# A change to a kernel

A Trainium2 kernel in raw Bass for eight cores. Each change is traced through the code before it is run; then its result is given, and at the end why.

## The inputs

From the reference program:

~~~python
D_MODEL = 1024
BATCH = 16
SEQ = 2048
DEPTH = 4
D_FF = 2816
FFN_RES_WEIGHT = 0.5
CONV_A_CH = 512
CONV_A_WIDTH = 31
CONV_B_CH = 512
CONV_B_WIDTH = 3
NSA_HEADS = 16
NSA_KV_GROUPS = 1
NSA_HEADS_PER_GROUP = NSA_HEADS // NSA_KV_GROUPS
HEAD_DIM = 64
CMP_BLOCK = 32
CMP_STRIDE = 16
CMP_HIDDEN = 128
SLC_BLOCK = 64
SLC_TOPK = 16
WINDOW = 512
Q_BLOCK = 128
POOL_WINDOWS = (2, 4, 8, 16)
POOL_GROUP_CH = 64
POOL_CH = len(POOL_WINDOWS) * POOL_GROUP_CH
REL_BUCKETS = 32
REL_MAX_DIST = 128
DN_ALPHA = (2 * DEPTH) ** 0.25
DN_BETA = (8 * DEPTH) ** -0.25
N_EVEN = (DEPTH + 1) // 2
N_ODD = DEPTH // 2
EVEN_IN = 2 * CONV_A_CH + 3 * CONV_B_CH
EVEN_OUT = CONV_A_CH + CONV_B_CH
NSA_Q = NSA_HEADS * HEAD_DIM
KV_W = NSA_KV_GROUPS * HEAD_DIM
NSA_GATES = 3 * NSA_HEADS
ODD_IN = NSA_Q + 6 * KV_W + NSA_GATES + POOL_CH
ODD_OUT = NSA_Q + POOL_CH
NEG_INF = -1e30
FORCE = 1e30
kernel_name = 'hybrid_conv_nsa_pool_macaron'
def setup_inputs(seed: int = 0) -> dict:
    key = jax.random.key(seed)
    keys = iter(jax.random.split(key, 40))
    def nrm(shape, scale):
        return jax.random.normal(next(keys), shape, jnp.float32) * scale
    D = D_MODEL
    return {
        'x': nrm((BATCH, SEQ, D), 1.0),
        'c': nrm((BATCH, D), 1.0),
        'ada_w': nrm((DEPTH, D, 9 * D), 0.2 * D ** -0.5),
        'ada_b': nrm((DEPTH, 9 * D), 0.02),
        'ln_g': 1.0 + nrm((DEPTH, 3, D), 0.02),
        'ln_b': nrm((DEPTH, 3, D), 0.02),
        'ffn_w_gate': nrm((DEPTH, 2, D, D_FF), D ** -0.5),
        'ffn_w_up': nrm((DEPTH, 2, D, D_FF), D ** -0.5),
        'ffn_w_down': nrm((DEPTH, 2, D_FF, D), DN_BETA * D_FF ** -0.5),
        'ev_w_in': nrm((N_EVEN, D, EVEN_IN), D ** -0.5),
        'ev_conv_a_w': nrm((N_EVEN, CONV_A_WIDTH, CONV_A_CH), CONV_A_WIDTH ** -0.5),
        'ev_conv_a_b': nrm((N_EVEN, CONV_A_CH), 0.02),
        'ev_norm_a_g': 1.0 + nrm((N_EVEN, CONV_A_CH), 0.02),
        'ev_norm_a_b': nrm((N_EVEN, CONV_A_CH), 0.02),
        'ev_conv_b_w': nrm((N_EVEN, CONV_B_WIDTH, CONV_B_CH), CONV_B_WIDTH ** -0.5),
        'ev_w_out': nrm((N_EVEN, EVEN_OUT, D), DN_BETA * EVEN_OUT ** -0.5),
        'od_w_in': nrm((N_ODD, D, ODD_IN), D ** -0.5),
        'od_cmp_pe_k': nrm((N_ODD, CMP_BLOCK, HEAD_DIM), 0.1),
        'od_cmp_pe_v': nrm((N_ODD, CMP_BLOCK, HEAD_DIM), 0.1),
        'od_cmp_w1_k': nrm((N_ODD, CMP_BLOCK * HEAD_DIM, CMP_HIDDEN), (CMP_BLOCK * HEAD_DIM) ** -0.5),
        'od_cmp_w2_k': nrm((N_ODD, CMP_HIDDEN, HEAD_DIM), CMP_HIDDEN ** -0.5),
        'od_cmp_w1_v': nrm((N_ODD, CMP_BLOCK * HEAD_DIM, CMP_HIDDEN), (CMP_BLOCK * HEAD_DIM) ** -0.5),
        'od_cmp_w2_v': nrm((N_ODD, CMP_HIDDEN, HEAD_DIM), CMP_HIDDEN ** -0.5),
        'od_pool_w': nrm((N_ODD, len(POOL_WINDOWS), POOL_GROUP_CH, POOL_GROUP_CH), POOL_GROUP_CH ** -0.5),
        'od_pool_scale': 1.0 + nrm((N_ODD, POOL_CH), 0.1),
        'od_w_out': nrm((N_ODD, ODD_OUT, D), DN_BETA * ODD_OUT ** -0.5),
        'rel_bias': nrm((REL_BUCKETS, NSA_HEADS), 0.5),
    }
~~~

## The kernel

This version passes the check below. Parts that the changes do not touch are left out, as marked.

~~~python
import heapq
import math
import numpy as np
import concourse.bass as bass
import concourse.mybir as mybir
from concourse.bass_utils import run_bass_kernel_spmd
F32 = mybir.dt.float32
BF16 = mybir.dt.bfloat16
AF = mybir.ActivationFunctionType
ALU = mybir.AluOpType
AX = mybir.AxisListType
D = 1024
S = 2048
NT = S // 128
DFF = 2816
NJ = DFF // 128
DEPTH = 4
NST = 3 * DEPTH
# ... lines 19 to 40 left out
        self.eng, self.fns, self.dur, self.prio, self.preds, self.nbytes = eng, fns, dur, prio, preds, nbytes
        self.cost = 1.0
class Prog:
# ... lines 44 to 52 left out
        self.ops = []
# ... lines 54 to 57 left out
        self.psum = nc.alloc_psum_tensor("psum", [128, 4096], F32)
    def _handle(self, space, name, shape, dt, off):
        key = (space, off, tuple(shape), str(dt))
# ... lines 61 to 70 left out
    def tile(self, name, shape, dt, off, space="sb"):
        n = int(np.prod(shape[1:])) * (2 if dt == BF16 else 4)
        h = self._handle(space, name, shape, dt, off)
        lo, hi = off, off + n
        deps, keep = set(), []
        for t in self.live[space]:
            segs, hit = [], False
            for a, b in t.segs:
                if a < hi and lo < b:
                    hit = True
                    if a < lo:
                        segs.append((a, lo))
                    if hi < b:
                        segs.append((hi, b))
                else:
                    segs.append((a, b))
            if hit:
                deps |= t.frontier()
                t.segs = segs
                t.dead = True
            if t.segs:
                keep.append(t)
        t = Tile(h, deps, [(lo, hi)])
        keep.append(t)
        self.live[space] = keep
        return t
# ... lines 97 to 101 left out
    def op(self, eng, dur, fns, r=(), w=(), prio=None, after=(), nbytes=0):
# ... lines 103 to 143 left out
    def dma(self, q, out, in_, nbytes, r=(), w=(), prio=None, after=(), transpose=False, cost=1.0, **kw):
        if transpose:
            f = lambda e: e.dma_start_transpose(out=out, in_=in_)
        else:
            f = lambda e: e.dma_start(out=out, in_=in_, **kw)
        i = self.op(q, 4.1e-6 * nbytes if transpose else 0.0, f, r, w, prio, after, nbytes)
        self.ops[i].cost = cost
        return i
# ... lines 152 to 161 left out
    def schedule(self):
        ops = self.ops
# ... lines 164 to 179 left out
        while True:
# ... lines 181 to 193 left out
            while f and f[0][0] <= best:
                _, i = heapq.heappop(f)
                heapq.heappush(rd, (ops[i].prio, i))
            _, i = heapq.heappop(rd)
# ... lines 198 to 220 left out
    def emit(self):
        nc, ops = self.nc, self.ops
        E = {"pe": nc.tensor, "act": nc.scalar, "dve": nc.vector, "pool": nc.gpsimd, "sp": nc.sync}
        sems, idx = [], {}
        for e in ("pe", "act", "dve", "pool"):
            idx[e] = len(sems)
            sems.append(nc.alloc_semaphore("s_" + e))
        base = {}
        for q, n in self.NSLOT.items():
            base[q] = len(sems)
            for j in range(n):
                sems.append(nc.alloc_semaphore("d_%s%d" % (q, j)))
# ... lines 233 to 235 left out
        last = [None] * n
# ... lines 237 to 239 left out
        for i in self.order:
            o = ops[i]
            e, eng = o.eng, E[o.eng]
# ... lines 243 to 261 left out
            for _, p in need:
                q = ops[p]
                if sn[q.slot] < q.cnt:
                    waits.append((q.slot, q.cnt))
                    np.maximum(sn, q.vc, out=sn)
            for s, c in waits[:0:-1]:
                eng.wait_ge(sems[s], c)
# ... lines 269 to 296 left out
class Ring:
    def __init__(self, P, name, shape, dt, off, n, space="sb"):
        self.P, self.name, self.shape, self.dt, self.n, self.space = P, name, shape, dt, n, space
        size = int(np.prod(shape[1:])) * (2 if dt == BF16 else 4)
        size = (size + 31) // 32 * 32
        self.offs = [off + i * size for i in range(n)] if not isinstance(off, (list, tuple)) else list(off)
        self.n = len(self.offs)
        self.i = 0
    def next(self):
        o = self.offs[self.i]
# ... lines 307 to 312 stand in the diff
            [(1, 0, 0), (1, 0, 1), (1, 2, 0), (1, 2, 1)]]
for _p in range(1, 6):
    for _k in (1, 0, 2):
        MODBANKS.append([(2 * _p + q // 2, _k, q % 2) for q in range(4)])
class Build:
    def __init__(self, stages=NST):
        self.nstages = stages
        nc = self.nc = bass.Bass("TRN2", target_bir_lowering=False)
        self.P = Prog(nc)
        self.inputs()
        self.common()
        self.gate = ()
        self.prologue()
        self.marks = []
        for s in range(stages):
            l, sub = divmod(s, 3)
# ... lines 329 to 338 left out
        return self.nc.dram_tensor(name, list(shape), F32, kind="ExternalInput").ap()
    def dint(self, name, shape, dt=F32):
        return self.P.dram(self.nc.dram_tensor(name, list(shape), dt, kind="Internal").ap())
    def mm(self, mms, r, w, dur=None, prio=None, after=(), part=0):
        if part and len(mms) > part:
            for i in range(0, len(mms), part):
                m = mms[i:i + part]
                self.mm(m, r, w, dur and dur * len(m) / len(mms), prio, after)
            return self.lastpe
        fns = []
        tot = 0.0
        for (o, l, rh, st, sp) in mms:
            fns.append(lambda e, o=o, l=l, rh=rh, st=st, sp=sp: e.matmul(o, l, rh, start=st, stop=sp, skip_group_check=True))
        if dur is None:
            n = 1
            for d in mms[0][2].shape[1:]:
                n *= d
            dur = len(mms) * max((n + 5) / 2400.0, 0.025)
        self.lastpe = self.P.op("pe", dur, fns, r, w, prio, after)
        return self.lastpe
# ... lines 359 to 365 left out
    def tt(self, out, in0, in1, op, r, w, n, eng="dve", rate=None, prio=None):
        rate = rate or (1.06e-3 if eng == "dve" else 2.2e-3)
        return self.P.op(eng, 0.15 + n * rate, lambda e: e.tensor_tensor(out=out, in0=in0, in1=in1, op=op), r, w, prio)
    def ts(self, out, in0, s1, s2, op0, op1, r, w, n, eng="dve", rate=1.06e-3, prio=None):
        if op1 is None:
            f = lambda e: e.tensor_scalar(out=out, in0=in0, scalar1=s1, scalar2=None, op0=op0)
        else:
            f = lambda e: e.tensor_scalar(out=out, in0=in0, scalar1=s1, scalar2=s2, op0=op0, op1=op1)
        return self.P.op(eng, 0.15 + n * rate, f, r, w, prio)
    def stt(self, out, in0, sc, in1, op0, op1, r, w, n, eng="dve", prio=None):
        return self.P.op(eng, 0.16 + n * 1.09e-3 + (1.1e-3 * n if eng == "pool" else 0), lambda e: e.scalar_tensor_tensor(out=out, in0=in0, scalar=sc, in1=in1, op0=op0, op1=op1), r, w, prio)
    def cp(self, out, in_, r, w, n, eng="dve", rate=1.1e-3, prio=None):
        if eng == "act":
            return self.P.op("act", 0.172 + n * 0.833e-3, lambda e: e.copy(out=out, in_=in_), r, w, prio)
        return self.P.op(eng, 0.15 + n * rate, lambda e: e.tensor_copy(out=out, in_=in_), r, w, prio)
    def ms(self, ap, val, w, eng="pool", n=64):
        return self.P.op(eng, 0.1 + n * 1e-3, lambda e: e.memset(ap, val), (), w)
    def bank(self, b, n=1):
        return self.P.tile("ps", (128, 512 * n), F32, b * 2048, "ps")
    def inputs(self):
        d = self.din
        self.x_d = d("x", (2, S, D))
# ... lines 388 to 392 left out
        self.wgu_d = d("wgu", (8, NJ, 128, 2048))
# ... lines 394 to 418 left out
        self.tabM_t = nc.dram_tensor("tabM", [16, 128, 384], BF16, kind="Internal")
        self.tabM = self.P.dram(self.tabM_t.ap())
        self.out = self.P.dram(nc.dram_tensor("out", [2, S, D], F32, kind="ExternalOutput").ap())
# ... lines 422 to 428 stand in the diff
        o = BASE + 161792
        self.xin = Ring(P, "xin", (128, D), F32, o, 3); o += 3 * 4096
        self.zr = Ring(P, "z", (128, D), F32, o, 3); o += 3 * 4096
        self.hbr = Ring(P, "hb", (128, D), BF16, o, 2); o += 2 * 2048
        self.vo = {}
        for n in ("G", "A1", "A0", "lg", "lb"):
            self.vo[n] = o
# ... lines 436 to 440 left out
        self.smtop = o
# ... lines 442 to 461 stand in the diff
        return c
    def mod_g(self, bank, psb):
        ps = psb()
        yield from self.mod_mms(bank, ps)
        c = self.mod_load(bank)
        self.tt(c[:, 0:512], ps[:, 0:512], c[:, 0:512], ALU.add, [ps, c], [c], 512)
# ... lines 468 to 493 stand in the diff
        P.dma("sp", x[0:33, 0:16], self.rbx_d[:, :], 2112, w=[(x, 0)])
        P.dma("sp", x[0:33, 16:400], self.ohp_d[:, :], 50688, w=[(x, 1)])
        for h8 in range(2):
            r = self.xin.next()
            rb = r[0:33, :].rearrange("p (h n) -> p h n", h=8)
            self.cp(rb, x[0:33, h8 * 8:h8 * 8 + 8].unsqueeze(2).to_broadcast([33, 8, 128]), [x], [r], 1024)
            for h in range(0, 8, 2):
                t = self.hbr.next()
                for i in range(2):
                    ps = psb()
                    self.mm([(ps[:, 0:384], rb[:, h + i, :], x[0:33, 16:400], True, True)], [r, x], [ps], dur=0.7)
                    self.cp(t[:, i * 384:(i + 1) * 384], ps[:, 0:384], [ps], [(t, i)], 384, "act")
                h0 = h8 * 8 + h
                P.dma("sp", self.tabM[h0:h0 + 2].rearrange("h p n -> p h n"), t[:, 0:768].rearrange("p (h n) -> p h n", h=2), 128 * 1536,
                      r=[t], w=[(self.tabM, h0)])
        yield
    def prologue(self):
        P = self.P
        cT = self.P.tile("cT", (128, 8, 2), F32, BASE + 59392)
        zpad = P.tile("zpad", (128, 4, 32), BF16, BASE + 59392 + 64)
        P.dma("sp", cT[:], self.cT_d.rearrange("(k p) b -> p k b", p=128), 8192, w=[cT])
        self.ms(self.condT[:], 0.0, [self.condT], "dve")
        self.act(self.condT[:, :, 0:2], cT[:], AF.Silu, [cT], [self.condT], 16)
        self.ms(zpad[:], 0.0, [zpad], "pool", 128)
# ... lines 518 to 545 stand in the diff
            t = self.P.tile("v" + n, (128, D), F32, self.vo[n])
            self.P.dma("sp", t[:], self.vecd[s, ty, b:b + 1, :].to_broadcast([128, D]), 128 * 4096,
                       r=[(self.vecd, (s, ty, 0)), (self.vecd, (s, ty, 1))], w=[t])
            v[n] = t
        return v
    def wo_load(self, s, b, wo, src, n):
        g = self.vecs(s, b, ("G",), (0,))["G"]
        for c in range(n):
# ... lines 554 to 567 stand in the diff
        P = self.P
        gt = b * NT + t
        rows = slice(t * 128, (t + 1) * 128)
        x = self.xin.next()
        src = self.x_d[b, rows, :] if s == 0 else self.xs[b, rows, :]
        P.dma("sp", x[:], src, 128 * 4096, r=[(self.xs, gt)], w=[x])
        z = self.zr.next()
        sm = self.sm.next()
        acc = (lambda k: dict(accum_out=sm[:, k:k + 1])) if norm == "act" else (lambda k: {})
        for h in range(2):
            hs = slice(h * 512, (h + 1) * 512)
# ... lines 579 to 590 left out
        if norm == "act":
# ... lines 592 to 596 left out
            self.tt(sm[:, 2:3], sm[:, 6:7], sm[:, 5:6], ALU.subtract, [(sm, 5), (sm, 6)], [(sm, 1)], 1)
# ... lines 598 to 601 left out
            P.op("dve", 0.2, lambda e: e.bn_aggr(out=sm[:, 0:2], in_=st[:].rearrange("p (a c) -> p a c", a=2)), [st], [(sm, 0)])
            P.op("dve", 0.15, lambda e: e.tensor_scalar_add(out=sm[:, 2:3], in0=sm[:, 1:2], scalar1=EPS), [(sm, 0)], [(sm, 1)])
# ... lines 604 to 614 stand in the diff
                self.stt(hb[:, h], z[:, h], rs, v["A0"][:, h], ALU.mult, ALU.add, [(z, i), (sm, 2), v["A0"]], [(hb, i)], D // parts)
            P.dma("sp", self.hs[(s + 1) % 2][b, rows, :], hb[:], 128 * 2048, r=[hb], w=[(self.hs[(s + 1) % 2], gt)])
        for i, h in enumerate(hf):
            self.stt(x[:, h], x[:, h], rs, v["lb"][:, h], ALU.mult, ALU.add, [(x, i), (sm, 2), v["lb"]], [(x, i)], D // parts)
        if last:
# ... lines 620 to 627 stand in the diff
        P = self.P
        fi = 2 * l + f
# ... lines 630 to 642 stand in the diff
        NA = 18
        wd = None
        for blk in range(4):
            b = blk // 2
            if blk % 2 == 0:
# ... lines 648 to 659 stand in the diff
                if k not in ats:
                    ats[k] = P.tile("act", (128, {0: 12, 12: NA - 12, NA: NJ - NA}[k], 1024), BF16, ACT_O + k * 2048)
                return ats[k], j - k
# ... lines 663 to 670 stand in the diff
                for u in range(2):
                    for q in range(2):
# ... lines 673 to 679 stand in the diff
                    sg = sgr.next()
                    self.act(sg[:], pss[0, q][:], AF.Silu, [pss[0, q]], [sg], 512)
                    self.tt(ta[:, ja, q * 512:(q + 1) * 512], sg[:], pss[1, q][:], ALU.mult, [sg, pss[1, q]], [(ta, (ja, q))], 512)
                if blk == 0 and j in (6, 9, 12, 15):
                    if wd is None:
                        wd = P.tile("wd", (128, NJ, D), BF16, WD_O)
                    c0 = (j - 6) * 2
                    c1 = min(NJ, c0 + 6)
                    P.dma("pool", wd[:, c0:c1, :], self.w_down[l, f, c0 * 128:c1 * 128, :].rearrange("(c p) d -> p c d", p=128),
# ... lines 689 to 702 stand in the diff
                if j >= 1:
                    while mods and next(mods[0], 1) == 1:
                        mods.pop(0)
            for mg in mods:
# ... lines 707 to 713 stand in the diff
                    for c0 in range(0, NJ, 6):
                        c1 = min(NJ, c0 + 6)
                        self.mm([(y[:], at(j)[0][:, at(j)[1], t * 128:(t + 1) * 128], wd[:, j, h * 512:(h + 1) * 512], j == 0, j == NJ - 1) for j in range(c0, c1)],
                                [(at(j)[0], (at(j)[1], t // 4)) for j in range(c0, c1)] + [(wd, c0)], [y])
                    return y
                self.ln_tail(s, b, t0 + t, yfn, v)
    def wcast(self, fi, j):
        if fi < 8 and j < NJ:
            wb = self.wb[fi % 2]
            self.P.dma("pool", wb[j], self.wgu_d[fi, j], 128 * 8192, w=[(wb, j)], after=self.gate)
    def even(self, s, jl):
        P = self.P
        P.boost = 0
        o = BASE
        hTr = Ring(P, "hTe", (128, 8, 512), BF16, o, 2); o += 16384
# ... lines 729 to 763 left out
        for gg in (1, 0, 3, 4, 2):
# ... lines 765 to 770 left out
        for g8 in range(8):
# ... lines 772 to 776 left out
            hT = hTr.next()
# ... lines 778 to 781 left out
            for c in range(4):
                th = Cc = M = CB = None
                for gg in (1, 0, 3, 4, 2):
                    ps = pr.next()
# ... lines 786 to 793 stand in the diff
                    elif gg == 0:
                        self.stt(U[:, c, :], th[:], 1.0, ps[:], ALU.add, ALU.mult, [th, ps], [(U, c)], 512)
                    elif gg == 3:
                        Cc = Ccr.next()
                        self.cp(Cc[:], ps[:], [ps], [Cc], 512, "act")
                    elif gg == 4:
# ... lines 800 to 812 left out
            for sh in range(4):
                c0 = g * 512 + 4 - sh
# ... lines 815 to 844 left out
            for t in range(4):
                tc = slice(t * 128, (t + 1) * 128)
                def yfn(h):
                    y = yb.next()
                    hs = slice(h * 512, (h + 1) * 512)
# ... lines 850 to 855 left out
    def odd(self, s, jl):
        P = self.P
        win = self.od_w_in[jl]
        o = BASE
# ... lines 860 to 866 stand in the diff
        bP = P.tile("biasP", (128, 4, 4, 128), BF16, o); o += 4096
        bD = P.tile("biasD", (128, 4, 4, 128), BF16, o); o += 4096
        assert o <= BASE + 59392
# ... lines 870 to 875 left out
        c1 = P.tile("c1", (128, 4), F32, o); o += 32
# ... lines 877 to 882 left out
        wg = P.tile("wg", (128, 8, 48), BF16, o); o += 768
# ... lines 884 to 907 left out
        for _ in range(2):
            ks2.append(P.tile("ksT", (128, S), BF16, o)); o += 4096
            kw2.append(P.tile("kwT", (128, S), BF16, o)); o += 4096
            vs2.append(P.tile("vsw", (128, NT, 2, 65), BF16, o)); o += 4160
# ... lines 912 to 914 left out
        for _ in range(2):
            kc2.append([P.tile("kcT", (128, 128), BF16, o + i * 256) for i in range(2)]); o += 512
            vc2.append(P.tile("vcx", (128, 97), BF16, o)); o += 224
# ... lines 918 to 923 left out
        misc1 = Ring(P, "po", (128, 512), F32, [2048 * i for i in (6, 7)], 2, "ps")
        misc4 = Ring(P, "po", (128, 512), F32, [2048 * i for i in (4, 5, 6, 7)], 4, "ps")
        Sr = Ring(P, "pS", (128, 1024), F32, [0, 4096], 2, "ps")
        pvr = Ring(P, "pv", (128, 512), F32, [8192, 10240], 2, "ps")
        col = lambda c0, n: win[:, c0:c0 + n].rearrange("(k p) n -> p k n", p=128)
        for (d0, c0, n) in ((0, 1024, 128), (128, 1152, 64), (192, 1280, 64)):
            P.dma("pool", wA[:, :, d0:d0 + n], col(c0, n), 1024 * n * 4, w=[(wA, d0)])
        for (d0, c0) in ((0, 1216), (64, 1344)):
            P.dma("pool", wV[:, :, d0:d0 + 64], col(c0, 64), 1024 * 256, w=[(wV, d0)])
        P.dma("pool", wu[:], col(1456, 256), 1 << 20, w=[wu])
        def loads1():
# ... lines 935 to 945 left out
            for b in range(2):
                self.ms(uh2[b][:, :, 0, :], 0.0, [(uh2[b], -1)], "dve", 32)
            self.ms(shb[64:96, :], 0.0, [shb], "dve", 64)
            P.dma("pool", shb[64:81, :], self.shiftbig_d[:, :], 16864, w=[shb])
            P.dma("pool", idb[:], self.ident_d[:, :], 65536, w=[idb])
            for b in range(2):
                for i in range(2):
                    self.ms(kc2[b][i][:], 0.0, [(kc2[b][i], 0), (kc2[b][i], 1)], "dve", 40)
# ... lines 954 to 965 stand in the diff
            for b in range(2):
                self.ms(vs2[b][:, :, :, 64:65], 1.0, [(vs2[b], -1)], "pool", 32)
                self.ms(ks2[b][64:96, :], 0.0, [(ks2[b], "x0")], "pool", 2048)
                self.ms(kw2[b][64:128, :], 0.0, [(kw2[b], "x0")], "pool", 2048)
                P.dma("pool", ks2[b][96:128, :], self.bi_d[:, :], 262144, w=[(ks2[b], "x1")])
            self.ms(wbd[:], 0.0, [wbd], "dve", 256)
            for gi in range(4):
                hh, cc = gi % 2, gi // 2
                P.dma("pool", wbd[hh * 64:(hh + 1) * 64, cc, hh * 64:(hh + 1) * 64], self.od_pool_w[jl, gi], 16384, r=[], w=[wbd])
            P.dma("sp", psc[:], self.od_pool_scale[jl], 1024, w=[psc])
            P.dma("sp", cor[:], self.corrw_d[:, :, :], 16384, w=[cor])
        def loads3():
# ... lines 978 to 981 left out
            P.dma("sp", bb[:], self.bbig_d[:, :], 32768, w=[bb], after=g)
            P.dma("sp", idf[:], self.ident_d[:, :], 65536, w=[idf], after=g)
        def w1_piece(i, ring):
            w = ring.next()
            P.dma("pool", w[:], self.od_w1[jl, :, i * 8:(i + 1) * 8, :], 128 * 4096, w=[w])
            return w
        state = {}
# ... lines 989 to 995 stand in the diff
            gs = slice(g * 512, (g + 1) * 512)
            for ch in range(2):
                ps = ring.next()
                self.mm([(ps[:], wA[:, k, ch * 128:(ch + 1) * 128], hT[:, k, :], k == 0, k == 7) for k in range(8)], [wA, hT], [ps], part=2)
                if ch == 0:
                    self.cp(kvc[:, gs], ps[:], [ps], [(kvc, g)], 512, prio=len(P.ops) - 600)
# ... lines 1002 to 1005 left out
            for t in range(4):
                self.mm([(ps[:, t * 128:(t + 1) * 128], hT[:, k, t * 128:(t + 1) * 128], wV[:, k, :], k == 0, k == 7) for k in range(8)],
                        [wV, hT], [(ps, t)], dur=8 * 0.06, part=4)
            self.cp(vs[:, g * 4:g * 4 + 4, :, 0:64], ps[:].rearrange("p (t a d) -> p t a d", t=4, a=2), [ps, (vs, -1)], [(vs, g)], 512, prio=len(P.ops) - 600)
            uh = uh2[b]
            ps = ring.next()
            for c in range(2):
                self.mm([(ps[:, c * 32:(c + 1) * 32], wu[:, k, c * 128:(c + 1) * 128], hT[:, k, :].rearrange("p (a t) -> p a t", a=2)[:, :, 240:256], k == 0, k == 7)
                         for k in range(8)], [wu, hT], [(ps, c)], dur=8 * 0.025)
            self.cp(uh[:, :, 2 * g + 1:2 * g + 3, :], ps[:, 0:64].rearrange("p (c a t) -> p c a t", c=2, a=2), [ps], [(uh, g)], 64, prio=len(P.ops) - 600)
# ... lines 1016 to 1023 stand in the diff
                pa, pb = p0[:, 0:128], p1[:, 0:128]
                pr_ = [p0, p1]
            pp = (pa, pb)
            wring = w1r if b else Ring(P, "w1", (128, 8, 128), BF16, list(w1r.offs) + [w1o, w1o + 2048], 4)
            for i in range(4):
                w = w1_piece(i, wring)
                for j in range(2):
                    ms = []
                    for l8 in range(4 * j, 4 * j + 4):
                        l = i * 8 + l8
                        for r in range(2):
                            R = slice(r * 64, (r + 1) * 64)
                            ms.append((pp[r][:, 0:127], w[R, l8, :], kvc[R, l:l + 2017:16], l == 0, l == 31))
                    if b == 0:
                        for l8 in range(4 * j, 4 * j + 4):
                            l = i * 8 + l8
                            for r in range(2):
                                R = slice(r * 64, (r + 1) * 64)
                                ms.append((pp[r][:, 127:128], w[R, l8, :], peT[R, l:l + 1], False, l == 31))
                    self.mm(ms, [w, kvc, peT], pr_, dur=4 * 0.06)
            for r in range(2):
                if b == 0:
                    self.cp(c1[:, r:r + 1], pp[r][:, 127:128], pr_, [(c1, r)], 1)
                xh, th, hd = xhr.next(), thr.next(), hid.next()
                self.ts(xh[:, 0:127], pp[r][:, 0:127], c1[:, r:r + 1], None, ALU.add, None, pr_ + [(c1, r)], [xh], 127)
                self.act(th[:, 0:127], xh[:, 0:127], AF.Tanh, [xh], [th], 127, scale=0.5)
                self.stt(hd[:, 0:127], th[:, 0:127], 1.0, xh[:, 0:127], ALU.add, ALU.mult, [th, xh], [hd], 127)
                po = ring.next()
                if r == 0:
                    self.mm([(po[0:64, 0:127], w2k[:], hd[:, 0:127], True, True)], [w2k, hd], [po])
                    for x in kc:
                        self.ts(x[0:64, 0:127], po[0:64, 0:127], 0.5, None, ALU.mult, None, [po], [(x, 0)], 127)
                else:
                    self.mm([(po[0:127, 0:64], hd[:, 0:127], w2v[:], True, True)], [w2v, hd], [po])
                    self.ts(vc[0:127, 0:64], po[0:127, 0:64], 0.5, None, ALU.mult, None, [po], [(vc, 0)], 64)
        def qgroup(b, gr, slot, ring):
            if ("hT", b, gr // 2) not in state:
                hT = hTr.next()
                self.load_hT(s, b, gr // 2 * 4, 4, hT[:], hT)
                state["hT", b, gr // 2] = hT
            hT = state["hT", b, gr // 2]
            c0 = (gr % 2) * 256
            cs = slice(c0, c0 + 256)
            q = qt[slot]
            if gr < 4 and slot in dirty:
                dirty.remove(slot)
                self.ms(q[96:128], 0.0, [(q, 0), (q, 1), (q, "s0"), (q, "s1")], "dve", 1100)
# ... lines 1071 to 1078 stand in the diff
                        self.act(qo, qi, AF.Copy, [ps], [(q, c // 4)], 512, scale=0.125, prio=len(P.ops) - 600)
                    else:
                        self.ts(qo, qi, 0.125, None, ALU.mult, None, [ps], [(q, c // 4)], 512, prio=len(P.ops) - 600)
            ps = ring.next()
# ... lines 1083 to 1135 left out
        def evac_fn(b, Q, st, v, need_q):
            AHEAD = 600
            def evac(br, qb, hg, po, pv):
                half, par = divmod(hg, 2)
                hs = slice(4 * half, 4 * half + 4)
# ... lines 1141 to 1146 left out
                pb = len(P.ops) - AHEAD
# ... lines 1148 to 1182 left out
                def yfn(h):
                    yh = misc1.next()
                    hs = slice(h * 512, (h + 1) * 512)
                    for c0 in range(0, 10, 2):
                        self.mm([(yh[:], y[:, c, qs] if c < 2 else oc[:, c - 2, :], wo[:, (c + 8) % 10, hs], c == 0, c == 9) for c in range(c0, c0 + 2)],
                                [y, oc, wo], [yh])
                    return yh
                self.ln_tail(s, b, qb, yfn, v, "dve", 600, 2, True)
# ... lines 1191 to 1196 stand in the diff
        def attention(b, v):
            ks, kw, vs, kc, vc = ks2[b], kw2[b], vs2[b], kc2[b], vc2[b]
# ... lines 1199 to 1223 left out
            LOOK, AHEAD = 2, 600
            def begin(qb):
                st[qb] = dict(acc=self.zr.next(), ih=ihr.next() if qb >= 8 else None)
            def emit_S(si):
# ... lines 1228 to 1234 left out
                ms = []
                for p, (hg, kb, first, last) in enumerate(parts):
                    half, par = divmod(hg, 2)
                    hs = slice(4 * half, 4 * half + 4)
# ... lines 1239 to 1269 left out
            for si, (br, qb, parts) in enumerate(steps):
# ... lines 1271 to 1278 left out
                for p, (hg, kb, first, last) in enumerate(parts):
# ... lines 1280 to 1285 left out
                    self.mm([(pv[:, i, :], pt[:, p * 512 + i * 128:p * 512 + (i + 1) * 128], vap, first and i == 0, last and i == 3)
                             for i in range(4)], [pt] + vr, [po], dur=4 * (nv + 5) / 2400.0, prio=len(P.ops) - AHEAD)
                    if last:
                        evac(br, qb, hg, po, pv)
        for g in (1, 2, 3, 0):
# ... lines 1291 to 1305 stand in the diff
    large = 16 + (np.log(nf / np.float32(16)) / np.float32(math.log(128 / 16)) * np.float32(16)).astype(np.int32)
    return np.where(n < 16, n, np.minimum(large, 31))
def struct_consts():
# ... lines 1309 to 1323 left out
    jl = np.arange(128)[:, None]
# ... lines 1325 to 1335 left out
        for sp in range(64):
# ... lines 1337 to 1362 left out
def make_in_maps(inputs, ncores=8):
# ... lines 1364 to 1370 left out
    for bank, chunks in enumerate(MODBANKS):
        for q, (s, kind, hf) in enumerate(chunks):
            l, sub = divmod(s, 3)
# ... lines 1374 to 1394 left out
    col = lambda a: f(a).reshape(2, 4, 128).transpose(0, 2, 1)
# ... lines 1396 to 1424 left out
~~~

## The check

Each version is built for the chip and then run in the instruction-level simulator with its race detector on. The run must end, and the outputs must be finite and agree with the reference within bounds. A version can fail by a data race, a semaphore race, a deadlock, NaN or inf, wrong values, a read of memory that it has not written, or a refusal by the build. The simulator fills memory that was never written with NaN and refuses most reads of bytes that still belong to an earlier tile.

## Change 1, to the kernel above

~~~diff
--- before.py
+++ after.py
@@ -307,6 +307,7 @@
         self.i = (self.i + 1) % self.n
         return self.P.tile(self.name, self.shape, self.dt, o, self.space)
 BASE = 16512
+ACT_O, WD_O = BASE + 59392, BASE + 59392 + 45056
 TOP = 229344
 MODBANKS = [[(0, 0, 0), (0, 0, 1), (0, 1, 0), (0, 1, 1)],
             [(1, 1, 0), (1, 1, 1), (0, 2, 0), (0, 2, 1)],
@@ -422,7 +423,7 @@
         self.xs = self.dint("xs", (2, S, D))
         self.hs = [self.dint("hs%d" % i, (2, S, D), BF16) for i in range(2)]
         self.wb = [self.dint("wb%d" % i, (NJ, 128, 2048), BF16) for i in range(2)]
-        self.vecd = self.dint("vecd", (NST, 3, 2, D))
+        self.vecd = self.dint("vecd", (NST, 5, 2, D))
         self.ustk = self.dint("ustk", (2, 512, 32 + S), BF16)
     def common(self):
         P = self.P
@@ -442,20 +443,20 @@
         assert o <= TOP, o
         self.ms(self.mh[:, 0:1], -0.5, [self.mh], "dve")
         self.wa = Ring(P, "wa", (128, 4, 512), BF16, BASE + 149504, 3)
-    def mod_mms(self, bank, ps):
+    def mod_mms(self, bank, ps, ring=None):
         for k in range(8):
-            wa = self.wa.next()
+            wa = (ring or self.wa).next()
             self.P.dma("pool", wa[:], self.ada_p[bank, k].rearrange("p (q n) -> p q n", q=4), 128 * 8192, w=[wa], after=self.gate)
             self.mm([(ps[q * 32:(q + 1) * 32, :], self.condT[:, k, :], wa[:, q, :], k == 0, k == 7) for q in range(4)],
                     [wa, self.condT], [ps], dur=0.26)
             yield
-    def vec_store(self, t, c0, bank, kinds):
+    def vec_store(self, t, c0, bank, kinds, ty=None):
         for q, (s, kind, hf) in enumerate(MODBANKS[bank]):
             if s >= NST or kind not in kinds:
                 continue
-            ty = (2, 1, 0)[kind]
-            self.P.dma("sp", self.vecd[s, ty, :, hf * 512:(hf + 1) * 512], t[q * 32:q * 32 + 2, c0:c0 + 512], 4096,
-                       r=[t], w=[(self.vecd, (s, ty, hf))])
+            y = (2, 1, 0)[kind] if ty is None else ty
+            self.P.dma("sp", self.vecd[s, y, :, hf * 512:(hf + 1) * 512], t[q * 32:q * 32 + 2, c0:c0 + 512], 4096,
+                       r=[t], w=[(self.vecd, (s, y, hf))])
     def mod_load(self, bank):
         c = self.xin.next()
         self.P.dma("sp", c[:], self.modc[bank], 128 * 4096, w=[c])
@@ -468,26 +469,43 @@
         self.stt(c[:, 0:512], c[:, 0:512], 1.0, c[:, 512:1024], ALU.add, ALU.mult, [c], [c], 512)
         self.vec_store(c, 0, bank, (2,))
         yield
-    def mod_sc(self, bank, psb, mixed=False):
-        n = 64 if mixed else 128
-        z = self.zr.next()
+    def mod_scale(self, bank, psb, z, mixed=False):
         ps = psb()
         yield from self.mod_mms(bank, ps)
         c = self.mod_load(bank)
         self.tt(z[:, 0:512], ps[:, 0:512], c[:, 0:512], ALU.add, [ps, c], [z], 512)
-        self.stt(c[:, 512:1024], z[:, 0:512], 1.0, c[:, 512:1024], ALU.add, ALU.mult, [z, c], [c], 512)
+        self.ts(z[:, 0:512], z[:, 0:512], 1.0, None, ALU.add, None, [z], [z], 512)
+        self.tt(c[:, 512:1024], z[:, 0:512], c[:, 512:1024], ALU.mult, [z, c], [c], 512)
         self.vec_store(c, 512, bank, (1, 2))
+        if mixed:
+            self.vec_store(z, 0, bank, (1,), 3)
         yield
+    def mod_shift(self, bank, psb, z, mixed=False):
+        n = 64 if mixed else 128
         ps = psb()
-        yield from self.mod_mms(bank + 1, ps)
-        c = self.mod_load(bank + 1)
+        yield from self.mod_mms(bank, ps)
+        c = self.mod_load(bank)
         self.tt(z[:, 512:1024], ps[:, 0:512], c[:, 0:512], ALU.add, [ps, c], [z], 512)
-        self.stt(c[0:n, 512:1024], z[0:n, 0:512], 1.0, c[0:n, 512:1024], ALU.add, ALU.mult, [z, c], [c], 512)
+        if mixed:
+            self.vec_store(z, 512, bank, (0,), 4)
+        self.tt(c[0:n, 512:1024], z[0:n, 0:512], c[0:n, 512:1024], ALU.mult, [z, c], [c], 512)
         self.tt(c[0:n, 512:1024], z[0:n, 512:1024], c[0:n, 512:1024], ALU.add, [z, c], [c], 512)
         if mixed:
             self.stt(c[64:128, 512:1024], z[64:128, 512:1024], 1.0, c[64:128, 512:1024], ALU.add, ALU.mult, [z, c], [c], 512)
-        self.vec_store(c, 512, bank + 1, (0, 2))
+        self.vec_store(c, 512, bank, (0, 2))
         yield
+    def mod_sc(self, bank, psb):
+        z = self.zr.next()
+        yield from self.mod_scale(bank, psb, z)
+        yield from self.mod_shift(bank + 1, psb, z)
+    def mod_first(self, psb):
+        yield from self.mod_scale(1, psb, self.zr.next(), True)
+    def mod_second(self, psb):
+        z = self.zr.next()
+        self.ms(z[:, 0:512], 0.0, [z], "dve", 512)
+        for hf in range(2):
+            self.P.dma("sp", z[hf * 32:hf * 32 + 2, 0:512], self.vecd[1, 3, :, hf * 512:(hf + 1) * 512], 4096, r=[(self.vecd, (1, 3, hf))], w=[z])
+        yield from self.mod_shift(2, psb, z, True)
     def tables(self, psb):
         P = self.P
         x = self.xin.next()
@@ -518,28 +536,36 @@
         for b in range(2):
             P.dma("sp", self.ustk[b, :, 0:32].rearrange("(c p) t -> p c t", p=128), zpad[:], 32768, r=[zpad], w=[(self.ustk, (b, -1))])
         ps = self.bank(4)
-        for _ in self.mod_mms(0, ps):
-            pass
+        marks = []
+        for _ in self.mod_mms(0, ps, Ring(P, "wa0", (128, 4, 512), BF16, WD_O, 8)):
+            marks.append(self.lastpe)
+        self.gate = (marks[3],)
+        self.late = (marks[5],)
         c = self.mod_load(0)
         self.tt(c[:, 0:512], ps[:, 0:512], c[:, 0:512], ALU.add, [ps, c], [c], 512)
         self.tt(c[:, 0:512], c[:, 0:512], c[:, 512:1024], ALU.add, [c], [c], 512)
         self.vec_store(c, 0, 0, (0, 1))
-    def init_vecs(self, b, offs):
+    def init_vecs(self, s, b, types, offs):
         v = {}
-        for n, ty, o in zip(("A1", "A0"), (1, 2), offs):
+        for n, ty, o in zip(("A1", "A0"), types, offs):
             t = self.P.tile("i" + n, (128, D), F32, o)
-            self.P.dma("sp", t[:], self.vecd[0, ty, b:b + 1, :].to_broadcast([128, D]), 128 * 4096,
-                       r=[(self.vecd, (0, ty, 0)), (self.vecd, (0, ty, 1))], w=[t], after=self.gate)
+            self.P.dma("sp", t[:], self.vecd[s, ty, b:b + 1, :].to_broadcast([128, D]), 128 * 4096,
+                       r=[(self.vecd, (s, ty, 0)), (self.vecd, (s, ty, 1))], w=[t], after=self.gate)
             v[n] = t
         return v
-    def init_h(self, b, t, v):
+    def init_h(self, s, b, t, v, xr=None, hr=None, eng="dve"):
         P = self.P
-        x = self.xin.next()
-        P.dma("sp", x[:], self.x_d[b, t * 128:(t + 1) * 128, :], 128 * 4096, w=[x], after=self.gate)
-        hb = self.hbr.next()
-        self.tt(x[:], x[:], v["A1"][:], ALU.mult, [x, v["A1"]], [x], 1024)
-        self.tt(hb[:], x[:], v["A0"][:], ALU.add, [x, v["A0"]], [hb], 1024)
-        P.dma("sp", self.hs[0][b, t * 128:(t + 1) * 128, :], hb[:], 128 * 2048, r=[hb], w=[(self.hs[0], b * NT + t)])
+        x = (xr or self.xin).next()
+        g = b * NT + t
+        rows = slice(t * 128, (t + 1) * 128)
+        if s == 0:
+            P.dma("sp", x[:], self.x_d[b, rows, :], 128 * 4096, w=[x], after=self.gate)
+        else:
+            P.dma("sp", x[:], self.xs[b, rows, :], 128 * 4096, r=[(self.xs, g)], w=[x], after=self.gate)
+        hb = (hr or self.hbr).next()
+        self.tt(x[:], x[:], v["A1"][:], ALU.mult, [x, v["A1"]], [x], 1024, eng)
+        self.tt(hb[:], x[:], v["A0"][:], ALU.add, [x, v["A0"]], [hb], 1024, eng)
+        P.dma("sp", self.hs[s][b, rows, :], hb[:], 128 * 2048, r=[hb], w=[(self.hs[s], g)])
     def vecs(self, s, b, names, types):
         v = {}
         for n, ty in zip(names, types):
@@ -554,14 +580,14 @@
             x = self.xin.next()
             self.P.dma("sp", x[:], src[c * 128:(c + 1) * 128, :], 128 * 4096, w=[x])
             self.tt(wo[:, c, :], x[:], g[:], ALU.mult, [x, g], [(wo, c)], 1024, "pool")
-    def ln_vecs(self, s, b, gate=True):
+    def ln_vecs(self, s, b, gate=True, nxt=True):
         v = self.vecs(s, b, ("G",), (0,)) if gate else {}
-        if s + 1 < self.nstages:
+        if s + 1 < self.nstages and nxt:
             v.update(self.vecs(s + 1, b, ("A1", "A0"), (1, 2)))
         l, sub = divmod(s, 3)
         for n, src in (("lg", self.ln_g), ("lb", self.ln_b)):
             t = self.P.tile("v" + n, (128, D), F32, self.vo[n])
-            self.P.dma("sp", t[:], src[l, sub:sub + 1, :].to_broadcast([128, D]), 128 * 4096, w=[t])
+            self.P.dma("sp", t[:], src[l, sub:sub + 1, :].to_broadcast([128, D]), 128 * 4096, w=[t], after=self.gate if s == 0 else ())
             v[n] = t
         return v
     def ln_tail(self, s, b, t, yfn, v, norm="act", ahead=60, parts=1, folded=False):
@@ -604,11 +630,12 @@
         P.op("pool", 0.6, lambda e: e.tensor_tensor(out=sm[:, 3:4], in0=sm[:, 2:3], in1=self.mh[:, 0:1], op=ALU.pow), [(sm, 1), self.mh], [(sm, 2)])
         mu, rs = sm[:, 0:1], sm[:, 3:4]
         last = s == self.nstages - 1
-        hb = None if last else self.hbr.next()
+        noh = last or "A1" not in v
+        hb = None if noh else self.hbr.next()
         hf = [slice(i * D // parts, (i + 1) * D // parts) for i in range(parts)]
         for i, h in enumerate(hf):
             self.stt(x[:, h], z[:, h], mu, v["lg"][:, h], ALU.subtract, ALU.mult, [z, (sm, 0), v["lg"]], [(x, i)], D // parts)
-        if not last:
+        if not noh:
             for i, h in enumerate(hf):
                 self.stt(z[:, h], z[:, h], mu, v["A1"][:, h], ALU.subtract, ALU.mult, [z, (sm, 0), v["A1"]], [(z, i)], D // parts)
             for i, h in enumerate(hf):
@@ -620,8 +647,12 @@
             P.dma("sp", self.out[b, rows, :], x[:], 128 * 4096, r=[x], w=[(self.out, gt)])
         else:
             P.dma("sp", self.xs[b, rows, :], x[:], 128 * 4096, r=[x], w=[(self.xs, gt)])
-    def load_hT(self, s, b, t0, n, dst, key=None):
+    def load_hT(self, s, b, t0, n, dst, key=None, step=None):
         H = self.hs[s % 2]
+        if step:
+            for i in range(0, n, step):
+                self.load_hT(s, b, t0 + i, step, dst[:, :, i * 128:(i + step) * 128], (key[0], (key[1], i)))
+            return
         self.P.dma("sp", dst, H[b, t0 * 128:(t0 + n) * 128, :], n * 128 * 2048,
                    r=[(H, b * NT + t) for t in range(t0, t0 + n)], w=[key], transpose=True)
     def ffn(self, s, l, f):
@@ -630,13 +661,12 @@
         hTr = Ring(P, "hT", (128, 8, 1024), BF16, BASE, 2)
         wgr = Ring(P, "wgu", (128, 2, 8, 128), BF16, BASE + 32768, 5)
         sgr = Ring(P, "sg", (128, 512), F32, BASE + 53248, 3)
-        ACT_O, WD_O = BASE + 59392, BASE + 59392 + 45056
         gub = Ring(P, "gu", (128, 512), F32, [0, 2048, 4096, 6144], 4, "ps")
         yb = Ring(P, "y", (128, 512), F32, [8192 + 2048 * i for i in range(4)], 4, "ps")
         wb = self.wb[fi % 2]
         yn = lambda: yb.next()
-        plan = {0: [[self.mod_sc(1, yn, True)], [self.tables(yn)], [self.mod_sc(3, yn)], []],
-                2: [[self.mod_g(5, yn)], [self.mod_sc(6, yn)], [self.mod_g(8, yn)], []],
+        plan = {0: [[self.mod_first(yn)], [], [self.mod_second(yn), self.mod_sc(3, yn)], []],
+                2: [[self.mod_g(5, yn)], [], [self.mod_sc(6, yn)], [self.mod_g(8, yn), self.tables(yn)]],
                 3: [[], [self.mod_sc(9, yn)], [self.mod_g(11, yn)], []],
                 5: [[], [self.mod_sc(12, yn)], [self.mod_g(14, yn)], []],
                 6: [[], [self.mod_sc(15, yn)], [self.mod_g(17, yn)], []]}.get(s, [[], [], [], []])
@@ -648,12 +678,16 @@
                 v = None
             t0 = (blk % 2) * 8
             if s == 0 and blk == 0:
-                v0 = self.init_vecs(0, (self.vo["A1"], self.vo["A0"]))
+                v0 = self.init_vecs(0, 0, (1, 2), (self.vo["A1"], self.vo["A0"]))
+                xr = Ring(P, "x0", (128, D), F32, ACT_O + 24576, 5)
+                hr = Ring(P, "h0", (128, D), BF16, WD_O + 32768, 4)
                 for t in range(8):
-                    self.init_h(0, t, v0)
+                    self.init_h(0, 0, t, v0, xr, hr, "pool" if t % 4 == 1 else "dve")
             hT = hTr.next()
             for q in range(2):
-                self.load_hT(s, b, t0 + 4 * q, 4, hT[:, :, q * 512:(q + 1) * 512], (hT, q))
+                self.load_hT(s, b, t0 + 4 * q, 4, hT[:, :, q * 512:(q + 1) * 512], (hT, q), 1 if s + blk == 0 else 4)
+                if s + blk + q == 0:
+                    late = [self.late] * 2 + [(len(P.ops) - 1,)] * 3
             ats = {}
             def at(j):
                 k = 0 if j < 12 else 12 if j < NA else NA
@@ -663,8 +697,11 @@
             mods = list(plan[blk])
             for j in range(NJ):
                 wg = wgr.next()
-                if s == 0:
-                    P.dma("pool", wg[:], self.wgu_d[fi, j].rearrange("p (u k n) -> p u k n", u=2, k=8), 128 * 8192, w=[wg])
+                if s == 0 or fi == 1 and blk < 2:
+                    P.dma("pool", wg[:], self.wgu_d[fi, j].rearrange("p (u k n) -> p u k n", u=2, k=8), 128 * 8192, w=[wg],
+                          after=late[j] if s + blk == 0 and j < 5 else ())
+                    if fi and blk:
+                        P.dma("sp", wb[j].rearrange("p (u k n) -> p u k n", u=2, k=8), wg[:], 128 * 4096, r=[wg], w=[(wb, j)])
                 else:
                     P.dma("sp", wg[:], wb[j].rearrange("p (u k n) -> p u k n", u=2, k=8), 128 * 4096, r=[(wb, j)], w=[wg])
                 pss = {}
@@ -673,7 +710,7 @@
                         ps = gub.next()
                         pss[u, q] = ps
                         i = self.mm([(ps[:], wg[:, u, k, :], hT[:, k, q * 512:(q + 1) * 512], k == 0, k == 7) for k in range(8)],
-                                    [wg, (hT, q)], [ps])
+                                    [wg] + [(hT, (q, x)) for x in ((0, 1, 2, 3) if s + blk == 0 else (0,))], [ps])
                 self.gate = (i,)
                 ta, ja = at(j)
                 for q in range(2):
@@ -689,14 +726,16 @@
                           (c1 - c0) * 128 * 4096, w=[(wd, c0)], after=self.gate)
                 if s == 0:
                     if blk == 0 and 8 <= j < 16:
-                        self.init_h(0, j, v0)
+                        self.init_h(0, 0, j, v0)
                     if blk == 1 and j < 16:
                         if j == 0:
-                            v0 = self.init_vecs(1, (ACT_O + NA * 2048, ACT_O + NA * 2048 + 4096))
-                        self.init_h(1, j, v0)
-                    if blk >= 2 and j % 4 == 0:
-                        self.wcast(1, (blk - 2) * 6 + j // 4)
-                elif blk >= 1 and j % 3 == 0 and (s + 1) % 3 != 1:
+                            v0 = self.init_vecs(0, 1, (1, 2), (ACT_O + NA * 2048, ACT_O + NA * 2048 + 4096))
+                        self.init_h(0, 1, j, v0)
+                    if blk == 3 and j < 16 and self.nstages > 1:
+                        if j == 0:
+                            v0 = self.init_vecs(1, 0, (3, 4), (ACT_O + NA * 2048, ACT_O + NA * 2048 + 4096))
+                        self.init_h(1, 0, j, v0)
+                elif blk >= 1 and j % 3 == 0 and ((s + 1) % 3 != 1 or s == 6):
                     self.wcast(fi + 1, (blk - 1) * 8 + j // 3)
                 elif blk >= 2 and j % 4 == 0:
                     self.wcast(fi + 1, (blk - 2) * 6 + j // 4)
@@ -707,7 +746,7 @@
                 for _ in mg:
                     pass
             if v is None:
-                v = self.ln_vecs(s, b)
+                v = self.ln_vecs(s, b, nxt=s + b > 0)
             for t in range(8):
                 def yfn(h):
                     y = yb.next()
@@ -786,8 +825,6 @@
                     n0 = gg * 512 + c * 128
                     i = self.mm([(ps[:], win[:, k, n0:n0 + 128], hT[:, k, :], k == 0, k == 7) for k in range(8)], [(win, gg), hT], [ps])
                     self.gate = (i,)
-                    if gg == 1 and g8 >= 1 and c in (0, 2):
-                        self.wcast(4 * jl + 1, 12 + (g8 - 1) * 2 + c // 2)
                     if gg == 1:
                         th = thr.next()
                         self.act(th[:], ps[:], AF.Tanh, [ps], [th], 512, scale=0.5)
@@ -860,7 +897,8 @@
         wA = P.tile("wA", (128, 8, 256), BF16, o); o += 4096
         wV = P.tile("wV", (128, 8, 128), BF16, o); o += 2048
         hTr = Ring(P, "hTo", (128, 8, 512), BF16, o, 2); o += 16384
-        wq = P.tile("wq", (128, 8, 1024), BF16, o); o += 16384
+        hT0 = Ring(P, "hTq", (128, 8, 512), BF16, o, 2)
+        wqo = o; o += 16384
         wu = P.tile("wu", (128, 8, 256), BF16, o); o += 4096
         w1r = Ring(P, "w1", (128, 8, 128), BF16, o, 2); o += 4096
         kvc = P.tile("kvcT", (128, S), BF16, o); o += 4096
@@ -954,12 +992,14 @@
                 self.ms(vc2[b][:, 0:64], 0.0, [(vc2[b], 0)], "pool", 97)
                 self.ms(vc2[b][:, 64:65], 1.0, [(vc2[b], 0)], "pool", 1)
                 P.dma("pool", vc2[b][:, 65:97], self.ov_d[:, :], 16384, w=[(vc2[b], 0)])
-            P.dma("pool", wq[:], col(0, 1024), 1 << 22, w=[wq])
             for t, off in ((bD, 127), (bP, 255)):
                 for hg in range(4):
                     h0 = 8 * (hg // 2) + (hg % 2)
                     P.dma("sp", t[:, hg, :, :], self.skew(off + h0 * 49152, 383, 128), 262144 * 2, r=[self.tabM], w=[(t, hg)])
         def loads2():
+            wq = state["wq"] = P.tile("wq", (128, 8, 1024), BF16, wqo)
+            for c in range(0, 1024, 256):
+                P.dma("pool", wq[:, :, c:c + 256], col(c, 256), 1 << 20, w=[(wq, c)])
             P.dma("pool", wg[:], col(1408, 48), 196608, w=[wg])
             self.cp(qt[1][64:96], qt[0][64:96], [(qt[0], "x")], [(qt[1], "x")], 4096, rate=0.3e-3)
             self.ms(qt[1][96:128], 0.0, [(qt[1], "s0"), (qt[1], "s1")], "dve", 1100)
@@ -989,7 +1029,7 @@
         dirty = set()
         def kv(b, g, ring):
             ks, kw, vs = ks2[b], kw2[b], vs2[b]
-            hT = hTr.next()
+            hT = (hT0 if b == 0 and g in (1, 2) else hTr).next()
             self.load_hT(s, b, g * 4, 4, hT[:], hT)
             if g == 0:
                 state["hT", b, g] = hT
@@ -1016,8 +1056,8 @@
         def compress(b, ring):
             kc, vc = kc2[b], vc2[b]
             if ring is misc1:
-                ph = Sr.next()
-                pa, pb = ph[:, 0:128], ph[:, 512:640]
+                ph = ring.next()
+                pa, pb = ph[:, 0:128], ph[:, 256:384]
                 pr_ = [ph]
             else:
                 p0, p1 = ring.next(), ring.next()
@@ -1071,8 +1111,8 @@
             for c in range(0, 8, 2):
                 ps = ring.next()
                 for c2 in range(2):
-                    self.mm([(ps[:, c2 * 256:(c2 + 1) * 256], wq[:, k, (c + c2) * 128:(c + c2 + 1) * 128], hT[:, k, cs], k == 0, k == 7) for k in range(8)],
-                            [wq, hT], [(ps, c2)], part=4)
+                    self.mm([(ps[:, c2 * 256:(c2 + 1) * 256], state["wq"][:, k, (c + c2) * 128:(c + c2 + 1) * 128], hT[:, k, cs], k == 0, k == 7) for k in range(8)],
+                            [(state["wq"], c // 2 * 256), hT], [(ps, c2)], part=4)
                 for r in range(2):
                     qo, qi = q[0:64, r, c:c + 2, :], ps[r * 64:(r + 1) * 64].rearrange("p (c n) -> p c n", c=2)
                     if r == 0:
@@ -1191,6 +1231,8 @@
                 if b == 0 and qb < 10:
                     self.gate = (self.lastpe,)
                     self.wcast(4 * jl + 3, 12 + qb)
+                if b == 0 and qb == 14:
+                    compress(1, misc1)
                 if b == 0 and qb in (7, 9, 11, 13):
                     kv(1, {7: 1, 9: 2, 11: 3, 13: 0}[qb], misc1)
             return evac
@@ -1291,15 +1333,14 @@
             kv(0, g, misc4)
             if g == 1:
                 loads1()
-        loads2()
+            if g == 2:
+                loads2()
         compress(0, misc4)
         for b in range(2):
             if b:
                 self.wo_load(s, 1, wo, self.od_w_out[jl], 10)
             v = self.ln_vecs(s, b, False)
             attention(b, v)
-            if b == 0:
-                compress(1, misc1)
 def t5_bucket_np(dist):
     n = np.maximum(dist, 0)
     nf = np.maximum(n, 1).astype(np.float32)
~~~

### Trace

1. The hunks, in order.
   - `ACT_O, WD_O` become module constants.
   - `vecd` gets 5 types instead of 3.
   - `mod_mms` takes a ring and `vec_store` an explicit type. `mod_sc` splits into `mod_scale` and `mod_shift`, with new `mod_first` and `mod_second` that pass `1+scale` through `vecd[1,3]` and the shift through `vecd[1,4]`.
   - The prologue uses an 8-slot `wa0` ring and sets `gate` and `late`.
   - `init_vecs` and `init_h` take a stage, rings and an engine.
   - `ln_vecs` gets `nxt`, and `ln_tail` gets `noh`.
   - `load_hT` gets `step`.
   - The FFN plan moves, stage 1's batch 0 h is made in block 3 of stage 0, and fi=1 weights are loaded by casting DMA and stored to `wb` in block 1.
   - The `wcast` calls in `even` are removed, and s=6 casts over three blocks.
   - In `odd`, `hT0` borrows the space of `wq`, `loads2` moves earlier, `compress(1, misc1)` moves to qb 14, and its accumulators move from `Sr` to one `misc1` tile.

2. Do the constants and borrowed regions fit? `ACT_O` = 16512+59392 = 75904 and `WD_O` = 120960; `wd` takes 22·1024·2 = 45056 bytes and ends at BASE+149504, where `wa` starts. `wa0` is 8·4096 = 32768 from `WD_O`. `h0` is 4·2048 from `WD_O+32768`, ending at 40960 < 45056. `x0` is 5·4096 from `ACT_O+24576`, ending exactly at `WD_O`. The first act tile is 12·2048 = 24576, ending where `x0` begins. Later tiles over these bytes collect `deps |= t.frontier()`. Closed.

3. Does every `vecd` entry have a writer before its reader? `mod_first` runs bank 1: q 0,1 are stage 1 scale, q 2,3 stage 0 gate. `vec_store(c, 512, bank, (1, 2))` gives `vecd[1,1]` and `vecd[0,0]`, and `vec_store(z, 0, bank, (1,), 3)` gives `vecd[1,3]` after the `+1.0`. Block 0 drains its mods before `ln_vecs`. `mod_second` in block 2 reads `vecd[1,3]` into z rows 0:2 and 32:34, the rows bank 2 uses for (1,0,0) and (1,0,1); the memset fills the other rows. It writes types 4, 2 and 0. `ln_vecs(0, 1)` follows the drain of block 2, and `mod_sc(3)` is drained there too. Closed.

4. Is batch 0's stage 1 h right? `nxt=s + b > 0` is False for batch 0, so `noh` holds and no `hb` is made. Block 3 reads `xs[0, j]` for j = 0..15, all written by the tails of blocks 0 and 1, and computes x·(1+scale)+shift. That equals the folded form z·lg·(1+scale)+lb·(1+scale)+shift. Its vectors occupy `ACT_O+36864` to `+45056`; `at(18)` takes those bytes only at j = 18. Closed.

5. Do the split transposes match their readers? For s+blk = 0 the keys are (q,0)..(q,3), and the matmul lists all four. Otherwise `step` is 4, one key (q,0), and the matmul lists x = 0. `late` has 5 entries, used for j < 5, all naming earlier ops. Closed.

6. Does each `wb` tile have a writer? At fi=1, block 0 only reads `wgu_d`; block 1 stores `wb[j]` for all 22 j; blocks 2 and 3 read it. At s=6 the index is (blk-1)·8+j//3: 0..7, 8..15, 16..23, clipped at 22, so fi=5 is complete without the removed calls. The odd stages still supply 12..21 of fi=3 and fi=7. Closed.

7. Is `tabM` ready? `tables` now runs in stage 2, block 3; the first odd mixer is stage 4. Its psum, xin and hb allocations happen within one generator step. Closed.

8. Does `wq` overwrite a live `hT0`? The slots serve g = 1 and g = 2 of batch 0; `loads2` follows kv(0,2), so `P.tile("wq"...)` takes both readers as dependencies. The four loads have keys 0, 256, 512, 768, and `c // 2 * 256` for c = 0,2,4,6 gives the same ones. The projection uses `state["wq"]`, set by `loads2` inside the kv loop, before the attention calls. The moved memsets touch column 64 of `vs` and partitions 64 and up of `ks` and `kw`; the evacuations in lines 1002 to 1005 are left out. No printed conflict.

9. Has batch 1's kv finished when `compress(1, misc1)` runs? kv(1,...) runs at qb 7, 9, 11, 13 with groups 1, 2, 3, 0, and `compress` at qb 14, so `kvc` carries all four. `misc1` has banks 6 and 7. `ph` takes one, the first `po` the other, and the second `po` returns to the bank of `ph` only after `self.ts(xh...)` of r = 1 was recorded. Slot reuse closes.

10. What do the new accumulators share? The old line was `pa, pb = ph[:, 0:128], ph[:, 512:640]` on a 1024-wide tile: fp32 column 512 is byte 2048, so two banks. The new one is `ph[:, 0:128], ph[:, 256:384]` on a 512-wide tile: bytes 0..511 and 1024..1535 of one 2 KiB bank. Both outputs cover all 128 partitions, hence the same four quadrants.

11. Does the loop keep both groups open together? The list is built with l outside and r inside: `ms.append((pp[r][:, 0:127], w[R, l8, :], kvc[R, l:l + 2017:16], l == 0, l == 31))`. The order is pa l=0 start, pb l=0 start, pa l=1, pb l=1, up to pb l=31. The Trainium skill's PSUM page says a starting matmul clears the written bits of the whole 2 KiB bank on the quadrants it writes, and that an accumulating write to a clear bit overwrites.
   - pa, l=0: clears the bank, writes term 0, sets columns 0..126.
   - pb, l=0: clears the bank again, including pa's bits, writes term 0, sets columns 256..382.
   - pa, l=1: its bits are clear, so term 1 replaces term 0.
   - pb, l=1: bits set, adds correctly.
   - A middle trip, l=16, adds to both. At l=31 pa holds terms 1..31 and pb holds 0..31.

12. Does anything restore pa's first term? `c1` holds only the position part, computed for batch 0. The b = 0 branch that appends more matmuls is skipped for b = 1. `skip_group_check=True` in `mm` keeps the group check off. Batch 1's compressed-key hidden input therefore loses one of 32 block positions, all 64 channels of it. That is about 1/32 of the variance, near 18 percent in amplitude, and it feeds Tanh, `kcT`, the compressed scores and therefore the choice of selected blocks, in both odd stages.

13. Is there a collision too? r = 0 reads partitions 0:64 and r = 1 reads 64:128, so the two are different row tiles writing one bank × quadrant. The skill's PSUM page reports that such overlapping writes raise a collision. TensorE queue order settles the written bits in step 11; whether the simulator's detector reports two writes of one engine is not shown.

14. Weighing: the regions, vectors, weights and moved loads close. The certain fault is the same-bank pair of groups, which loses pa's first term on every schedule; all data stay finite. A bank conflict between row tiles is possible as an earlier report. The size of the error against the unseen bounds leaves some doubt, but batch 1's selection shifts in two layers. The forecast is wrong values.

Verdict before the run: it gives wrong values (chance of passing: 13 in 100).

### Result

The version failed with a data race.

~~~text
PsumBankConflict: PSUM bank conflict (core 0): PE WRITE(psum) and the earlier PE WRITE(psum) both use PSUM bank 6, partitions 0-31, and nothing orders them: the earlier instruction is PE instruction #22143 and engine PE is only synchronized with PE instructions through #22110. PSUM collision: two Tensor Engine matmuls from different row tiles (stationary operands at SBUF partitions 0 and 64, tiling mode 64x128) write the same PSUM bank quadrant (partitions 0-127 and 0-127) without ordering. The PE array runs different row tiles of one tiling mode concurrently; on trn2 this is NRT error 1004 (PSUM_COLLISION) at 4 or more fp32 columns per matmul and silently wrong sums at 1-2 columns.
Prior Instruction I-30840 :  PE Matmult wait:S[s_dve]>=3438 out=[dt.float32@psum_set+3072:[[4096, 128], [1, 127]]] in=[dt.bfloat16@kvcT_96_130_set:[[2048, 64], [16, 127]], dt.bfloat16@w1_135_169_set:[[1024, 64], [1, 128]]] start_tensor_calc=True stop_tensor_calc=False tile_size=(64, 128) tile_position=(0, 0) 
Current Instruction I-30841 :  PE Matmult out=[dt.float32@psum_set+3328:[[4096, 128], [1, 127]]] in=[dt.bfloat16@kvcT_96_130_set+131072:[[2048, 64], [16, 127]], dt.bfloat16@w1_135_169_set+65536:[[1024, 64], [1, 128]]] start_tensor_calc=True stop_tensor_calc=False tile_size=(64, 128) tile_position=(64, 0) 
~~~

## Trying a fix

Step 13 found this fault. I-30840 (`pa`, `psum_set+3072`, row tile 0) and I-30841 (`pb`, `+3328`, row tile 64) write one bank, 6, unordered. The `ph[:, 256:384]` line set it off. Separate `misc1` banks cure this and step 11's clearing, provided each r reads only its own tile.

~~~diff
--- before.py
+++ after.py
@@ -1056,12 +1056,7 @@
         def compress(b, ring):
             kc, vc = kc2[b], vc2[b]
-            if ring is misc1:
-                ph = ring.next()
-                pa, pb = ph[:, 0:128], ph[:, 256:384]
-                pr_ = [ph]
-            else:
-                p0, p1 = ring.next(), ring.next()
-                pa, pb = p0[:, 0:128], p1[:, 0:128]
-                pr_ = [p0, p1]
+            p0, p1 = ring.next(), ring.next()
+            pa, pb = p0[:, 0:128], p1[:, 0:128]
+            pr_ = [p0, p1]
             pp = (pa, pb)
             wring = w1r if b else Ring(P, "w1", (128, 8, 128), BF16, list(w1r.offs) + [w1o, w1o + 2048], 4)
@@ -1084,7 +1079,7 @@
             for r in range(2):
                 if b == 0:
-                    self.cp(c1[:, r:r + 1], pp[r][:, 127:128], pr_, [(c1, r)], 1)
+                    self.cp(c1[:, r:r + 1], pp[r][:, 127:128], [pr_[r]], [(c1, r)], 1)
                 xh, th, hd = xhr.next(), thr.next(), hid.next()
-                self.ts(xh[:, 0:127], pp[r][:, 0:127], c1[:, r:r + 1], None, ALU.add, None, pr_ + [(c1, r)], [xh], 127)
+                self.ts(xh[:, 0:127], pp[r][:, 0:127], c1[:, r:r + 1], None, ALU.add, None, [pr_[r], (c1, r)], [xh], 127)
                 self.act(th[:, 0:127], xh[:, 0:127], AF.Tanh, [xh], [th], 127, scale=0.5)
                 self.stt(hd[:, 0:127], th[:, 0:127], 1.0, xh[:, 0:127], ALU.add, ALU.mult, [th, xh], [hd], 127)
~~~

The two accumulators now occupy banks 6 and 7, so neither row tile writes or clears the other's bank. With two slots, the first `po` replaces `p0` after its only read, and the second replaces `p1` after its read; no dead tile is named. `Sr` stays untouched, and no space is added. The remaining risk is a later fault in left-out attention code or in the moved loads, which the first report hid. That risk is modest. Chance of passing: 85 in 100.

The patched version passed the check.

The run confirms that separate banks clear the report and that the outputs stay within bounds; the patched version was not run on a chip. The patch cures the fault and keeps the move to qb 14 and off `Sr`. It gives up the free second `misc1` bank during accumulation. No run tested the narrowed `pr_[r]` hunks alone, and how `op` treats a replaced tile is left out. No other printed place needs mending.

## Why change 1 failed

The deciding rule is in the message and on the Trainium skill's PSUM page: different row tiles of one tiling mode may not write one bank × quadrant at once, and PE queue order does not separate them. Before the change, the 1024-column `Sr` tile spanned two banks and kept the groups apart. A chip would be harmed: each of these matmuls writes 127 columns, far above the count from which error 1004 was measured.

The trace in hindsight. Step 13 found the exact pair but left it open: "whether the simulator's detector reports two writes of one engine is not shown". The check runs with the race detector on, and the PSUM page names TensorE writes from different row tiles as a collision. It would be met at the first r = 0, r = 1 pair, before any output is compared. Step 14 nevertheless ranked it below wrong values.

Step 11's clearing of `pa`'s bits follows from the skill page and is a second fault; its effect on the outputs was not run alone. Step 13's remark that TensorE queue order settles those bits goes too far, since neighbouring writes from different row tiles can overlap. For the same reason step 14's "on every schedule" is too strong. The 18 percent estimate in step 12 assumes equal, independent terms. The patched version has neither fault.

Step 9's claim that the second `po` returns to the bank of `ph` is right for two slots, but it checked slot reuse only. Step 10 established the shared bank and quadrants without asking about row tiles.

To carry over. When a change moves matmul accumulators into one PSUM bank, compare the start partitions of their stationary operands: different row tiles of one tiling mode writing the same bank × quadrant can collide despite PE queue order, unless a wait on the earlier matmul's completion or an explicit drain orders them. Check separately whether interleaved starting matmuls clear each other's written bits.
